# A change to a kernel

A Trainium2 kernel in raw Bass. Each change is traced through the code before it is run; then its result is given, and at the end why.

## The inputs

From the reference program:

~~~python
D_MODEL = 2048
BATCH = 1
SEQ = 256
DEPTH = 1
GDN_HEADS = 8
GDN_HEAD_DIM = 128
GDN_WIDTH = GDN_HEADS * GDN_HEAD_DIM
GDN_CONV = 4
GDN_CHUNK = 64
MOBA_HEADS = 8
MOBA_HEAD_DIM = 128
MOBA_WIDTH = MOBA_HEADS * MOBA_HEAD_DIM
MOBA_BLOCK = 256
MOBA_TOPK = 3
MOBA_Q_CHUNK = 16
REL_BUCKETS = 32
REL_MAX_DIST = 2048
D_FF = ((8 * D_MODEL // 3 + 255) // 256) * 256
PROJ_SPLITS = (GDN_WIDTH,) * 4 + (GDN_HEADS,) * 2 + (MOBA_WIDTH,) * 3 + (D_MODEL,) * 2
D_PROJ = sum(PROJ_SPLITS)
RMS_EPS = 1e-6
NEG_INF = -1e30
DEPTH_2 = 2
N_A = DEPTH_2 // 2
N_B = DEPTH_2 - N_A
A_QK_DIM = 128
A_V_DIM = 2 * A_QK_DIM
A_HEADS = D_MODEL // A_V_DIM
A_WIDTH = A_HEADS * A_V_DIM
B_HEAD_DIM = 128
B_HEADS = D_MODEL // B_HEAD_DIM
B_WIDTH = B_HEADS * B_HEAD_DIM
BLOCK = 128
NEG = -1e30
EPS = 1e-5
DN_ALPHA = (2.0 * DEPTH_2) ** 0.25
DN_BETA = (8.0 * DEPTH_2) ** -0.25
_drawn_inputs = setup_inputs
def setup_inputs(seed=0):
    out = dict(first_inputs(seed))
    for name, value in second_inputs(seed + 1).items():
        if name != "x":
            out[name + "_2"] = value
    return out
def setup_inputs(seed=0):
    import zlib
    import numpy as np
    out = dict(_drawn_inputs(seed))
    spreads = {}
    factors = {'q_norm_w': 4.722,
     'k_norm_w': 4.987,
     'b_mod_2': 5.634,
     'a_lam_q2_2': 2.698,
     'a_lam_k2_2': 8.0,
     'a_subln_g_2': 8.0,
     'kv_b_mod_2': 8.0}
    for name, (base, spread) in spreads.items():
        noise = np.random.default_rng([zlib.crc32(name.encode()), seed]).standard_normal(out[name].shape)
        drawn = base * np.exp(spread * noise) if base else spread * noise
        out[name] = __import__('jax').numpy.asarray(drawn.astype(out[name].dtype))
    for name, factor in factors.items():
        out[name] = (out[name] * factor).astype(out[name].dtype)
    return out
~~~

## The kernel

This version passes the check below. Parts that the changes do not touch are left out, as marked.

~~~python
import math
from contextlib import ExitStack
import numpy as np
import concourse.bass as bass
from concourse import mybir
F32 = mybir.dt.float32
F32R = mybir.dt.float32r
ALU = mybir.AluOpType
ACT = mybir.ActivationFunctionType
AX = mybir.AxisListType
ds = bass.ds
P = 128
# ... lines 13 to 19 left out
CHUNK = 64
# ... lines 21 to 24 left out
COLS = 512
SQ = 32
RING = 4
# ... lines 28 to 35 left out
IDENT, ONES, CAUSAL, DIST = 0, 128, 256, 384
# ... lines 37 to 40 left out
LEVEL_SIZES = [1, 2, 4, 8, 16, 32]
MIX_W, FFN_W, CONV_W = 0, 16, 32
QN_W, KN_W, C_VEC, B_MOD = 128, 129, 130, 146
KV_B, LAMS, LN_G, LN_B = 256, 288, 292, 308
# ... lines 45 to 50 stand in the diff
    keep = np.zeros((P, KEEP_ALL), np.float32)
    keep[:, IDENT:IDENT + P] = p == c
    keep[:, ONES:ONES + P] = 1.0
    keep[:, CAUSAL:CAUSAL + P] = np.where(c <= p, 0.0, NEG)
# ... lines 55 to 61 left out
    for n, s in enumerate(LEVEL_SIZES):
# ... lines 63 to 84 left out
def block_kernel(nc, x, norm_mix_w, w_in, conv_w, a_log, dt_bias, gdn_o_norm_w, q_norm_w, k_norm_w,
                 rel_bias, w_branch_gdn, w_branch_moba, w_out, norm_ffn_w, w_ffn_gate, w_ffn_up,
# ... lines 87 to 90 left out
    with ctx:
        at = [16512]
        def place(name, shape, dtype, offset=None):
            nbytes = 4 * int(np.prod(shape[1:]))
            if offset is None:
                offset = at[0]
# ... lines 97 to 104 stand in the diff
        modc = place("modc", [P, P], F32)
        small = place("small", [P, 464], F32)
        stage = place("stage", [P, 2, HALVES, COLS], F32)
        f_first = place("f_first", [P, H3, P], F32, at[0])
        gemv_w = place("gemv_w", [P, 2, COLS], F32)
        gemv_acc = place("gemv_acc", [P, COLS], F32)
# ... lines 111 to 117 stand in the diff
        def slot(name, n, shape, dtype=F32, extra=0):
            return place(name, shape, dtype, region + n * K8 + extra)
        conv_out = slot("conv_out", 0, [P, 3 * H1, T])
# ... lines 121 to 124 left out
        rows = slot("rows", 9, [P, 3, P], extra=1024)
        ws_hi = slot("ws_hi", 10, [P, KD, P], F32R)
        ws_lo = slot("ws_lo", 11, [P, KD, P], F32R)
        early = slot("early", 14, [P, EARLY_W], extra=0)
        HG = H1 // 2
        def half_slot(name, n, shape):
            return slot(name, 13 if n // 2 == 3 else 7 + n // 2, shape, extra=n % 2 * K8 // 2)
# ... lines 132 to 171 left out
        hid_lo = slot("hid_lo", 4, [P, KF, T], F32R, extra=KF * T * 4)
# ... lines 173 to 190 left out
        zf_sb = slot("zf_sb", 14, [P, 2, T], extra=6144)
        subln_bc = slot("subln_bc", 12, [P, T])
        dist = slot("dist", 13, [P, T])
        gate_bc = slot("gate_bc", 10, [P, D])
        gate_bias = slot("gate_bias", 11, [P, D])
        lng_bc = [slot(f"lng_bc{n}", (12, 4)[n], [P, D]) for n in range(2)]
# ... lines 197 to 203 stand in the diff
        stage_all = stage[:].rearrange("p a h c -> p (a h c)")
        queries_of = {"d": q_d, "f": q_f}
        outputs_of = {x: q[:].rearrange("p b t -> p (b t)") for x, q in queries_of.items()}
# ... lines 207 to 227 left out
        ident = keep[:, IDENT:IDENT + P]
        ones = keep[:, ONES:ONES + P]
        bank = [ctx.enter_context(nc.psum_tensor(f"bank{b}", [P, COLS], F32)) for b in range(8)]
        acc = (bank[0:2], bank[2:4])
        TURN, SPARE, MODB = 4, 6, 7
        spill = nc.dram_tensor("spill", (T, 8 * W1), F32).ap()
# ... lines 234 to 236 left out
        mods = nc.dram_tensor("mods", (MOD_COLS // P, P), F32).ap()
# ... lines 238 to 262 left out
        w_landed = [sem(f"w_landed{s}") for s in range(RING)]
        hi_done, lo_done, w_used = sem("hi_done"), sem("lo_done"), sem("w_used")
# ... lines 265 to 272 left out
        def signal(name):
            if name not in S:
                S[name] = sem(name)
            return S[name]
        PLAN = [
            ("qkv", 3, 16, 0), ("spill", 8, 16, 0), ("branch", D // COLS, 8, 2), ("w_out", 2, 16, 0),
            ("ffn", FF // COLS, 16, 2), ("down", 2, KF, 0),
# ... lines 280 to 285 stand in the diff
        MOD_FROM, MOD_PAUSE = {"qkv": 1}, {"spill": 6}
        class Product:
            pass
        CUT_AHEAD = {"qkv": 8, "branch": H1 // 2, "ffn": 8, "v2": 8, "o2": 8, "v3": 8, "k3": 8, "o3": 8}
        CUT_IN_BODY = {"branch": 2, "ffn": 2}
        products, unit0, body0, turn0, mod0, cut0 = {}, 0, 0, 0, 0, 0
        for name, bodies, units, turns in PLAN:
            pr = products[name] = Product()
            pr.bodies, pr.units, pr.unit0, pr.body0, pr.ahead0 = bodies, units, unit0, body0, turn0
            pr.turn0, pr.turns = turn0 + TURN_AHEAD.get(name, 0), turns
            pr.mods, pr.mod_from = MOD_IN.get(name, 0), MOD_FROM.get(name, 0)
            pr.mod0, pr.mod_pause = mod0 - pr.mod_from * pr.mods, MOD_PAUSE.get(name, bodies)
            pr.mod_kept = MOD_FIRST if mod0 >= MOD_FIRST else 0
            pr.cut_ahead0, pr.cut0 = cut0, cut0 + CUT_AHEAD.get(name, 0)
# ... lines 300 to 306 stand in the diff
        REST = MOD_REST // 2
        def without_mod(pr, i):
            return not pr.mods or (isinstance(i, int) and (i < pr.mod_from or i == pr.mod_pause))
        def mod_base(pr, i):
            return pr.mod0 - (pr.mods if isinstance(i, int) and i > pr.mod_pause else 0)
        def mod_part(pr, i, j, lag):
            part = pr.units // max(pr.mods, 1)
            return j // part if not without_mod(pr, i) and j % part == lag else None
        PACE = {"d": (3, 1, H2), "f": (3, 2, H3)}
        def heads_at(p, slot, lag):
            up, down, heads = PACE[p]
            return [h for h in range(heads) if 1 + up * h // down + lag == slot]
# ... lines 319 to 329 left out
        ROWS_APART = {"o2": 2, "o3": RING}
# ... lines 331 to 338 left out
        def _(sp):
# ... lines 340 to 344 left out
            def load(pr, i, j, w, pair, col):
                if not (isinstance(i, int) and pr.unit0 + i * pr.units + j < RING):
                    sp.wait_ge(lo_done, i * pr.units + (pr.unit0 + j - RING + 1))
                src = w[2 * P * pair:2 * P * (pair + 1), ds(col, COLS)].rearrange("(t p) n -> p t n", p=P)
                sp.dma_start(raw[:, j % RING], src).then_inc(w_landed[j % RING], 16)
# ... lines 350 to 358 left out
            def load_gemv(pr, i, j, w, col):
# ... lines 360 to 366 left out
                if not (isinstance(i, int) and (n + i * pr.mods) * KD + k < 2):
                    sp.wait_ge(gemv_step, i * (pr.mods * KD) + (n * KD + k - 1))
# ... lines 369 to 451 left out
        def _(pe):
            def turn(n, src, bank_read=None, banks=(TURN, TURN + 1)):
# ... lines 454 to 458 left out
                for f in range(2):
                    for th in range(HALVES):
                        ins = pe.transpose(b[:, f * T + th * P:f * T + (th + 1) * P], src(f, th), ident)
                ins.then_inc(turned, 1)
            def turn_all(n0, pairs, block_of, bank_read=None, banks=(TURN, TURN + 1)):
                for q in range(pairs):
                    def src(f, th, q=q):
                        return block_of(2 * q + f, th)
                    src.parity = (n0 + q) % 2
                    turn(n0 + q, src, bank_read and bank_read(q), banks)
# ... lines 469 to 476 left out
            def rows_apart(pr, i, x, hi, lo, units, late):
                for th in range(HALVES):
                    for u in range(units - late, units):
                        j = x * units + u
                        pe.wait_ge(lo_done, i * pr.units + (pr.unit0 + j + 1))
                        s = j % RING
                        o = acc[x][th][:]
# ... lines 484 to 492 stand in the diff
                        ins.then_inc(signal("upper_rows"), 1)
            def chunk(pr, i, x, hi, lo, units, between=None, cut_by=None, late=0):
                if not (isinstance(i, int) and pr.body0 + i == 0):
                    pe.wait_ge(drained[x], i * 2 + 2 * pr.body0)
                for u in range(units - late):
# ... lines 498 to 500 left out
                    pe.wait_ge(lo_done, i * pr.units + (pr.unit0 + j + 1))
                    s = j % RING
                    for t in range(2):
                        k = 2 * u + t
# ... lines 505 to 513 stand in the diff
                if late:
                    rows_apart(pr, i, x, hi, lo, units, late)
            def across_chunk(pr, i, x, hi, lo, between, cut_by=None):
                if not (isinstance(i, int) and pr.body0 + i == 0):
                    pe.wait_ge(drained[x], i * 2 + 2 * pr.body0)
                half = pr.units // 2
                for u in range(half):
                    j = x * half + u
                    if cut_by and j in cut_by:
                        pe.wait_ge(turn_free, cut_by[j])
                    pe.wait_ge(lo_done, i * pr.units + (pr.unit0 + j + 1))
                    s = j % RING
                    for t in range(2):
# ... lines 527 to 533 stand in the diff
                    ins.then_inc(w_used, 1)
                    between(j)
            def mod_sums(b, n0, chunks, col):
                lhs = gemv_sums[:, n0:n0 + chunks].rearrange("p n s -> p (n s)")
                return pe.matmul(bank[b][0:chunks * COLS // SQ, col:col + SQ], lhs, quads[:], start=True, stop=True)
            def first_mods():
                pe.wait_ge(gemv_cut, 2 * MOD_FIRST)
                mod_sums(MODB, 0, BATCH, 0)
                mod_sums(MODB, BATCH, BATCH, SQ)
                mod_sums(MODB, 2 * BATCH, MOD_FIRST - 2 * BATCH, 2 * SQ).then_inc(mod_sum, 1)
            def rest_of_mods():
                pe.wait_ge(gemv_cut, 2 * MOD_CHUNKS)
                mod_sums(PROBS_T, 0, REST, 0)
                mod_sums(PROBS_T, REST, REST, SQ).then_inc(mod_sum, 1)
# ... lines 548 to 563 left out
            pe.transpose(bank[SPARE][:, 3 * P:3 * P + KD], rows[0:KD, 0], ident[0:KD, 0:KD]).then_inc(signal("mix_sum"), 1)
# ... lines 565 to 610 left out
            def delta_net():
# ... lines 612 to 616 left out
                for at_ in range(2, NORM_SLOTS):
# ... lines 618 to 624 left out
                    for r in NORMED_AT.get(at_, ()):
                        if placed == 0:
                            pe.wait_ge(signal("over_roots"), 1)
                            pe.wait_ge(turn_free, products["branch"].ahead0)
# ... lines 629 to 650 left out
                n0 = products["branch"].ahead0
# ... lines 652 to 662 left out
                pe.wait_ge(turn_free, products["branch"].turn0)
# ... lines 664 to 699 left out
            def delta_group(hg):
# ... lines 701 to 761 left out
                def values(th):
                    for h in range(HG):
                        for q in range(2):
                            rr = rows_of_chunk(q)
                            ins = pe.matmul(bank[6][rr, h * P:(h + 1) * P], inv_t[rr, th, h], v_beta[rr, th, h], start=True,
                                            stop=True)
                    return ins
                values(0).then_inc(signal("u_sum"), 1)
                yield from rest(2)
                pe.wait_ge(signal("u_copied"), 2 * hg + 1)
                values(1).then_inc(signal("u_sum"), 1)
                yield from rest(2)
                for n in range(T // CHUNK):
                    th, r0 = n // 2, CHUNK * (n % 2)
# ... lines 776 to 798 left out
                    if n % 2:
                        o = [bank[6][:, h * P:(h + 1) * P] for h in range(HG)]
                        for h in range(HG):
                            for q in range(2):
                                r1 = rows_of_chunk(q)
# ... lines 804 to 859 left out
            turning_x("w_out", mix_hi, mix_lo, "ffn", last_mixed, mixed_cut)
            pr = products["ffn"]
            def ffn_body(i):
                first = isinstance(i, int) and i == 0
                def due(j):
                    if j == 1 and first:
                        last_x("w_out", "ffn")
# ... lines 867 to 869 left out
                chunk(pr, i, 1, u2_hi, u2_lo, pr.units // 2, due)
            ffn_body(0)
            with pe.Fori(1, pr.bodies) as i:
                ffn_body(i)
# ... lines 874 to 880 stand in the diff
                    turn_stage(pr, pr.bodies - 1, 1)
                    first_mods()
                if j == products["down"].units // 2 - 1:
                    mod_columns(0)
            turning_x("down", hid_hi, hid_lo, "v2", down_first, {KF // 2 - 2: pr.turn0 + pr.bodies * pr.turns})
# ... lines 886 to 892 left out
            def turn_probs(p, h, src):
# ... lines 894 to 896 left out
                for c in range(3):
                    ins = pe.transpose(bank[PROBS_T][:, c * P:(c + 1) * P], src[:, c * P:(c + 1) * P], ident)
# ... lines 899 to 946 left out
            pe.matmul(bank[SPARE][:, 128:130], ones, small[:, LAM:LAM + 2], start=True, stop=True).then_inc(
# ... lines 948 to 973 left out
            for i in range(2):
                def due(j, i=i):
# ... lines 976 to 980 left out
                    for c in range(4):
                        if i * products["v3"].units + j == S2_SLOTS[c]:
                            turn_x(products["k3"], c)
                plain_body("v3", i, s_hi, s_lo, due, {q: pr.ahead0 + q + 1 for q in range(8)} if i == 0 else None)
            pe.wait_ge(turn_free, products["k3"].turn0)
            for i in range(2):
                across_body("k3", i, s_hi, s_lo)
            def fcols_due(j):
                if j == 9:
                    pe.wait_ge(signal("f_ready"), 1)
                    for th in range(HALVES):
                        ins = pe.transpose(bank[SPARE][:, th * H3:(th + 1) * H3], zf_sb[0:H3, 0, th * P:(th + 1) * P],
                                           ident[0:H3, 0:H3])
                    ins.then_inc(signal("cols_sum"), 1)
            across_body("q3", 0, s2_hi, s2_lo)
            across_body("q3", 1, s2_hi, s2_lo, fcols_due)
            def out_turn_f(c):
                turn_outputs(products["o3"], "f", lambda o, f, th: o[:, f * T + th * P:f * T + (th + 1) * P], 1, c)
            gate_product("g3", "f", DH, 1, out_turn_f)
            second_out("o3", "f", out_turn_f)
# ... lines 1001 to 1005 left out
        def _(act):
            own = Chain(act, act_own)
            def split(pr, i, j):
# ... lines 1009 to 1016 stand in the diff
                for j in range(pr.units):
                    if between:
                        between(j)
                    if finish and j == pr.units - 2:
                        finish()
                    if not isinstance(i, int) or pr.unit0 + i * pr.units + RING + j < limit:
                        split(pr, i, j)
                    if j % half == half - 1 and not (finish and j == pr.units - 1):
                        act.wait_ge(w_used, i * pr.units + (pr.unit0 + j + 1))
# ... lines 1026 to 1028 left out
            def mod_rows_of(n0, chunks):
                return mods[n0 * 4:(n0 + chunks) * 4, :].rearrange("r (q c) -> (r q) c", c=SQ)
            def first_mods():
                act.wait_ge(mod_sum, 1)
                act.copy(gemv_row[:].rearrange("p b c -> p (b c)"), bank[MODB][:, 0:2 * SQ]).then_inc(mod_copied, 1)
                last = (MOD_FIRST - 2 * BATCH) * COLS // SQ
                act.copy(gemv_last[0:last], bank[MODB][0:last, 2 * SQ:3 * SQ]).then_inc(mod_copied, 1)
# ... lines 1036 to 1038 left out
                act.dma_start(mod_rows_of(2 * BATCH, MOD_FIRST - 2 * BATCH), gemv_last[0:last]).then_inc(mod_stored, 16)
            def rest_of_mods():
                rows_used = REST * COLS // SQ
                act.wait_ge(mod_sum, 2)
                act.copy(gemv_row[0:rows_used].rearrange("p b c -> p (b c)"), bank[PROBS_T][0:rows_used, 0:2 * SQ]).then_inc(
# ... lines 1044 to 1047 left out
            def hi_of_turn(n, parity, dst, scale_col=None, banks=(TURN, TURN + 1)):
                act.wait_ge(turned, n + 1)
                b = bank[banks[parity]]
                if scale_col is None:
                    act.copy(dst, b[:].rearrange("p (f t) -> p f t", f=2)).then_inc(turn_hi, 1)
# ... lines 1053 to 1064 left out
                act.wait_ge(x_in[th], 16)
                own.inc(act.activation(xn[:, th], xs[:, th], ACT.Square, accum_out=sm(SS + th)))
            own.wait()
# ... lines 1068 to 1074 stand in the diff
            act.wait_ge(signal("cols_set"), 1)
            for q in range(4):
                operand_high(q)
                if q < 3:
                    first_high(q + 1)
            def first_due(j):
# ... lines 1081 to 1083 left out
                if j == 6:
                    act.wait_ge(signal("ws_in"), 16)
                    act.wait_ge(signal("ws_zero"), 1)
                    act.copy(ws_hi[:, :, 0:H1], ws_raw[:, :, 0:H1])
                    act.copy(ws_hi[:, :, 32:32 + H1], ws_raw[:, :, H1:2 * H1]).then_inc(signal("ws_high"), 1)
# ... lines 1089 to 1091 left out
            def silu_conv(i, q):
                pr = products["qkv"]
# ... lines 1094 to 1130 left out
            def spill_drain(pr, i, x):
# ... lines 1132 to 1139 left out
                act.dma_start(halves(spill[:, first:first + COLS]), stage[:, x]).then_inc(out_sem, 16)
            four = "p (h c) -> p h c"
            def delta_net():
# ... lines 1143 to 1165 left out
                first, values = slice(0, 2 * H1), slice(2 * H1, 3 * H1)
# ... lines 1167 to 1197 left out
                n0 = products["branch"].ahead0
# ... lines 1199 to 1208 left out
                n0 = n0 + H1 // 2
                act.wait_ge(turn_free, n0)
                for q in range(H1):
                    act.wait_ge(turned, n0 + q + 1)
# ... lines 1213 to 1230 left out
            def copy_turned(p, h, dst):
# ... lines 1232 to 1234 left out
                act.copy(dst[:, h % 2], bank[PROBS_T][:, 0:3 * P]).then_inc(signal(p + "_turn_copied"), 1)
            def yb_high(h):
                act.wait_ge(signal("b_out"), h + 1)
                act.copy(yb_hi[:, h], bank[OUTS][:, 0:T]).then_inc(signal("yb_high"), 1)
# ... lines 1239 to 1244 left out
            def delta_group(hg):
# ... lines 1246 to 1257 left out
                act.copy(inv[hg][:], blocks(bank[5][:])).then_inc(signal("inv_copied"), 1)
                yield
                for lv in range(1, LV):
                    yield
                    act.wait_ge(signal("y_sum"), 5 * hg + lv)
                    act.copy(y_sb[:], blocks(bank[4][:])).then_inc(signal("y_copied"), 1)
# ... lines 1264 to 1266 left out
                for th in range(HALVES):
                    act.copy(chunk_columns(w_t[hg][:], th), blocks(bank[4 + th][:])).then_inc(
# ... lines 1269 to 1272 left out
                else:
# ... lines 1274 to 1276 left out
                    act.dma_start(z_sb[:], halves(spill[:, SPILL_Z:SPILL_Z + W1])).then_inc(signal("z_in"), 16)
                    act.dma_start(onorm_bc[:], bc_vector(gdn_o_norm_w[0])).then_inc(signal("onorm_in"), 16)
                yield from rest(6)
                for th in range(HALVES):
                    act.wait_ge(signal("o_sum"), 2 * hg + th + 1)
                    act.copy(o_gdn[:, HG * hg:HG * hg + HG, th], bank[6][:].rearrange(four, h=HG)).then_inc(
# ... lines 1283 to 1286 left out
            for i in range(pr.bodies):
# ... lines 1288 to 1291 left out
                body("spill", i, spill_drain, between)
            pr = products["branch"]
            def load_gates(i):
                act.wait_ge(signal("spilled" + "AB"[i % 2]), 16 * (products["spill"].bodies - 1 + i // 2))
                for x in range(2):
# ... lines 1297 to 1299 left out
                    act.dma_start(gates[:, :, first:first + COLS],
                                  halves(spill[:, SPILL_GATES + first:SPILL_GATES + first + COLS])).then_inc(
# ... lines 1302 to 1331 left out
            for i in range(2):
# ... lines 1333 to 1337 left out
                body("w_out", i, nothing, between)
            pr = products["ffn"]
# ... lines 1340 to 1354 left out
            def hidden_high(j, i):
                if j == 4:
                    his_of_stage(products["ffn"], i, 1, hid_hi)
            body("ffn", 0, silu_gate, norm_due)
            with act.Fori(1, pr.bodies - 1) as i:
                body("ffn", i, silu_gate, lambda j: hidden_high(j, i - 1))
            last = pr.bodies - 1
            body("ffn", last, silu_gate, lambda j: hidden_high(j, last - 1))
# ... lines 1363 to 1369 stand in the diff
            def v3_operand(q):
                pr, blocks = products["v3"], h_stage(q)
                if q % 2 and q > 1:
                    odd_block(q)
# ... lines 1374 to 1377 left out
                act.copy(s_hi[:, 2 * q:2 * q + 2], blocks).then_inc(turn_hi, 1)
            def odd_block(q):
                pr, blocks = products["v3"], h_stage(q)
# ... lines 1381 to 1388 left out
            for i in range(2):
                def between(j, i=i):
                    if i == 0 and j == 5:
                        first_mods()
                    if i == 0 and j == 9:
                        mod_rows_in(0)
# ... lines 1395 to 1406 left out
            def value_drain(pr, i, x):
                act.copy(v_sb[:, 0, ds(i * (2 * COLS) + x * COLS, COLS)], acc[x][0][:]).then_inc(drained[x], 1)
# ... lines 1409 to 1442 left out
            def out_copy(p, h, width):
                act.copy(outputs_of[p][:, 2 * h * width:2 * (h + 1) * width], bank[OUTS][:, 0:2 * width]).then_inc(
                    signal(p + "_out_copied"), 1)
            def copy_turned2(p, h):
# ... lines 1447 to 1449 left out
                act.copy(work_t[:, h % 2], bank[PROBS_T][:, 0:3 * P]).then_inc(signal(p + "_turn_copied"), 1)
# ... lines 1451 to 1477 left out
            act.activation(sm(LAM, 2), bank[SPARE][:, 128:130], ACT.Exp).then_inc(signal("lam_exp"), 1)
# ... lines 1479 to 1484 left out
            body("v2", 0, value_drain, last_h)
            body("v2", 1, value_drain)
# ... lines 1487 to 1492 left out
            def forget_weights(i, j):
                if i == 0 and j == 7:
                    act.wait_ge(signal("ws_in"), 32)
                    act.wait_ge(signal("ws_zero"), 2)
                    act.copy(ws2_hi[:, :, 0:H3], ws2_raw[:]).then_inc(signal("ws_high"), 1)
# ... lines 1498 to 1501 left out
            for i in range(2):
                def between(j, i=i):
# ... lines 1504 to 1509 left out
                    for c in range(4):
                        if i * products["v3"].units + j == S2_SLOTS[c] + 2:
                            high_of_h(2, 2 * c, s2_hi)
                            high_of_h(2, 2 * c + 1, s2_hi)
                body("v3", i, value_drain, between)
# ... lines 1515 to 1519 left out
            across_product("k3", k_t, 1.0)
# ... lines 1521 to 1525 left out
            across_product("q3", q_f, SCALE)
            gate_product("g3", "f", DH, 1, "o3")
            layer_tail("o3", "f", 1)
        @block.vector
        def _(dve):
            own = Chain(dve, dve_own)
# ... lines 1532 to 1538 stand in the diff
                part = pr.units // pr.mods
                m, k = j // part, j % part
                if k >= KD:
                    return
                n = mod_base(pr, i) + m
                c_k, w_k = c_act[:, k:k + 1], gemv_w[:, k % 2]
                dve.wait_ge(gemv_landed[k % 2], i * (pr.mods * 8 * KD) + (n * 8 * KD + 16 * (k // 2 + 1)))
                if k == 0:
                    if not (isinstance(i, int) and i * pr.mods + n == 0):
                        dve.wait_ge(gemv_cut, i * (pr.mods * 2) + 2 * n)
                    dve.tensor_scalar(gemv_acc[:], w_k, c_k, None, ALU.mult).then_inc(gemv_step, 1)
                    return
                dve.wait_ge(gemv_step, i * (pr.mods * KD) + (n * KD + k))
                dve.scalar_tensor_tensor(out=gemv_acc[:], in0=w_k, scalar=c_k, in1=gemv_acc[:], op0=ALU.mult,
                                         op1=ALU.add).then_inc(gemv_step, 1)
                if k == KD - 1:
                    dve.wait_ge(gemv_step, i * (pr.mods * KD) + (n * KD + KD))
                    dve.transpose(gemv_t[:], gemv_acc[:]).then_inc(gemv_cut, 1)
                    dve.wait_ge(gemv_cut, i * (pr.mods * 2) + (2 * n + 1))
                    if isinstance(i, int) and i * pr.mods + n == MOD_FIRST:
                        dve.wait_ge(mod_sum, 1)
                    dve.tensor_reduce(gemv_sums[:, ds(i * pr.mods + (n - pr.mod_kept), 1)].rearrange("p n s -> p (n s)"),
                                      gemv_t[:].rearrange("p (b c) -> p b c", c=SQ), AX.X, ALU.add).then_inc(gemv_cut, 1)
            def body(name, i, drain, between=None, limit=UNITS, finish=None):
                pr = products[name]
                half = pr.units // 2
                for j in range(pr.units):
# ... lines 1566 to 1573 left out
                    if j % half == half - 1:
                        dve.wait_ge(w_used, i * pr.units + (pr.unit0 + j + 1))
                        drain(pr, i, j // half)
            def lo_of_turn(n, parity, dst, hi, scale_col=None, banks=(TURN, TURN + 1)):
                dve.wait_ge(turn_hi, n + 1)
                b = bank[banks[parity]]
                if scale_col is None:
                    dve.tensor_tensor(dst, b[:].rearrange("p (f t) -> p f t", f=2), hi.bitcast(F32), ALU.subtract).then_inc(
                        turn_free, 1)
                    return
                for f in range(2):
                    ins = dve.scalar_tensor_tensor(out=dst[:, f], in0=b[:, f * T:(f + 1) * T],
                                                   scalar=cols[:, scale_col + f:scale_col + f + 1],
                                                   in1=hi[:, f].bitcast(F32), op0=ALU.mult, op1=ALU.subtract)
# ... lines 1588 to 1599 left out
            def scaled_x(c):
                part = slice(c * COLS, (c + 1) * COLS)
                for th in range(HALVES):
                    dve.tensor_scalar(xn[:, th, part], xs[:, th, part], sm(RR + th), None, ALU.mult).then_inc(
# ... lines 1604 to 1610 stand in the diff
            dve.tensor_copy(cols[:, 0:KD], bank[SPARE][:, 3 * P:3 * P + KD]).then_inc(signal("cols_set"), 1)
            dve.wait_ge(signal("root_x"), 1)
            own.link(dve.reciprocal(sm(RR, HALVES), sm(RR, HALVES)))
            scaled_x(0)
# ... lines 1615 to 1626 left out
            def first_due(j):
# ... lines 1628 to 1630 left out
                if j == 5:
                    dve.wait_ge(signal("cols_sum"), 1)
                    for n, r in enumerate(ROWS_USED):
                        first = 0 if n else KD
                        ins = dve.tensor_copy(cols[:, n * P + first:n * P + r], bank[SPARE][:, n * P + first:n * P + r])
                    ins.then_inc(signal("cols_set"), 1)
                    dve.wait_ge(signal("cols_set"), 2)
                if j == 6:
                    dve.wait_ge(signal("keep_in"), 16)
                    dve.tensor_reduce(quads[:], ident.rearrange("p (q c) -> p c q", c=SQ), AX.X, ALU.add).then_inc(
# ... lines 1641 to 1645 left out
                if j == 7:
                    dve.wait_ge(signal("ws_high"), 1)
                    dve.tensor_tensor(ws_lo[:, :, 0:H1], ws_raw[:, :, 0:H1], ws_hi[:, :, 0:H1].bitcast(F32), ALU.subtract)
                    dve.tensor_tensor(ws_lo[:, :, 32:32 + H1], ws_raw[:, :, H1:2 * H1], ws_hi[:, :, 32:32 + H1].bitcast(F32),
                                      ALU.subtract).then_inc(signal("ws_split"), 1)
            TAPS = 4
            def conv_pair(pr, i, q):
                x = q // 2
                dve.wait_ge(w_used, i * pr.units + (pr.unit0 + (x + 1) * pr.units // 2))
# ... lines 1655 to 1674 left out
            def decay_gates(j):
                if j == 7:
# ... lines 1677 to 1683 left out
                    dve.tensor_tensor(gates8[hd, 0], gates8[hd, 0], gates8[hd, 1], ALU.subtract).then_inc(
                        signal("softplus_arg"), 1)
                if j == 10:
# ... lines 1687 to 1693 left out
                    dve.tensor_tensor(gates8[hd, 3].rearrange("h (n c) -> h n c", c=CHUNK),
                                      by_chunk[:, :, CHUNK - 1:CHUNK].broadcast_to([H1, T // CHUNK, CHUNK]), by_chunk,
                                      ALU.subtract).then_inc(signal("g_summed"), 1)
# ... lines 1697 to 1715 left out
            def delta_net():
                yield from rest(3)
                placed = 0
                for at_ in range(3, NORM_SLOTS):
# ... lines 1720 to 1728 left out
                    if at_ == 13:
                        dve.wait_ge(signal("cols_sum"), 2)
                        dve.tensor_copy(small[:, GCOL:GCOL + 64], bank[SPARE][:, 0:64]).then_inc(signal("cols_set"), 1)
# ... lines 1732 to 1750 left out
                cut0, n0 = products["branch"].cut_ahead0, products["branch"].ahead0
# ... lines 1752 to 1755 left out
                dve.tensor_copy(rel_rows[0:H1, 0:T], bank[SPARE][0:H1, 0:T]).then_inc(signal("rel_ready"), 1)
# ... lines 1757 to 1805 left out
            def yb_low(h):
                dve.wait_ge(signal("yb_high"), h + 1)
                dve.tensor_tensor(yb_lo[:, h], bank[OUTS][:, 0:T], yb_hi[:, h].bitcast(F32), ALU.subtract).then_inc(
# ... lines 1809 to 1812 left out
            def delta_group(hg):
# ... lines 1814 to 1856 left out
                dve.tensor_tensor(inv_t[:], over_blocks(early[:, UNIT:UNIT + CHUNK]), l_level[:], ALU.subtract).then_inc(
# ... lines 1858 to 1865 left out
                def update(x, bk):
                    dve.tensor_tensor(x[:], x[:], blocks(bank[bk][:]), ALU.subtract).then_inc(signal("inv_updated"), 1)
# ... lines 1868 to 1889 left out
                for n in range(1, T // CHUNK):
# ... lines 1891 to 1894 left out
                    dve.tensor_tensor(v_new[rr, th], u_gdn[rr, th], bank[4][rr].rearrange(four, h=HG),
                                      ALU.subtract).then_inc(signal("v_new"), 1)
# ... lines 1897 to 1942 left out
            body("branch", 0, branch_drain, first_branch)
            with dve.Fori(1, pr.bodies - 1) as i:
                body("branch", i, branch_drain, lambda j: mixed_low(j, i - 1))
            body("branch", products["branch"].bodies - 1, branch_drain,
# ... lines 1947 to 1987 left out
            def mod_columns(n):
                r0, r1 = ((0, 48), (48, 128))[n]
# ... lines 1990 to 2011 left out
            def block_low(q):
                dve.wait_ge(turn_hi, products["v3"].cut_ahead0 + q + 1)
                dve.tensor_tensor(s_lo[:, 2 * q:2 * q + 2], h_stage(q), s_hi[:, 2 * q:2 * q + 2].bitcast(F32),
                                  ALU.subtract).then_inc(turn_free, 1)
# ... lines 2016 to 2024 left out
            def h_low(pr, q, hi, lo):
                dve.wait_ge(turn_hi, pr.cut_ahead0 + q + 1)
                dve.tensor_tensor(lo[:, 2 * q:2 * q + 2], stage[:, q % 2, 0].rearrange("p (f t) -> p f t", f=2),
                                  hi[:, 2 * q:2 * q + 2].bitcast(F32), ALU.subtract).then_inc(turn_free, 1)
            pr = products["down"]
            for i in range(2):
                def between(j, i=i):
# ... lines 2032 to 2035 left out
                    for c in chunks_due(pr, i, j):
                        h_pair(products["v2"], 0, 2 * c)
                        h_pair(products["v2"], 0, 2 * c + 1)
                    for c in chunks_due(pr, i, j - 2):
                        h_low(products["v2"], 2 * c, s_hi, s_lo)
                        h_low(products["v2"], 2 * c + 1, s_hi, s_lo)
                body("down", i, add_to_x, between)
            def plain(name, drain):
                with dve.Fori(0, products[name].bodies) as i:
                    body(name, i, drain)
            def across(dst, scale):
                def across_drain(pr, i, x):
                    dve.tensor_scalar(dst[:, ds(i * 8 + 4 * x + 2, 2)], acc[x][1][:].rearrange("p (f t) -> p f t", f=2),
                                      scale, None, ALU.mult).then_inc(drained[x], 1)
                return across_drain
            def value_drain(pr, i, x):
                dve.tensor_copy(v_sb[:, 1, ds(i * (2 * COLS) + x * COLS, COLS)], acc[x][1][:]).then_inc(drained[x], 1)
            def residual_drain(pr, i, x, ths=range(HALVES)):
# ... lines 2054 to 2061 left out
                layer, chunk = int(pr is products["o3"]), 2 * i + x
# ... lines 2063 to 2070 left out
            def layer_tail(name, p, layer, extra=None):
# ... lines 2072 to 2090 left out
                def last_of_x():
# ... lines 2092 to 2101 left out
                    dve.wait_ge(w_used, pr.unit0 + pr.bodies * pr.units)
# ... lines 2103 to 2158 left out
            def decayed(h):
# ... lines 2160 to 2165 left out
                dve.scalar_tensor_tensor(out=s[:, P:3 * P], in0=b[:, P:3 * P], scalar=sm(FCOL + H3 + h), in1=f_rows[:, h],
                                         op0=ALU.add, op1=ALU.subtract).then_inc(signal("f_biased"), 1)
# ... lines 2168 to 2222 left out
            body("v2", 0, value_drain, last_h)
            body("v2", 1, value_drain)
# ... lines 2225 to 2227 left out
            def o2_due(i, j):
# ... lines 2229 to 2234 left out
                if i == 0 and j == 9:
                    dve.wait_ge(signal("ws_high"), 2)
                    dve.tensor_tensor(ws2_lo[:, :, 0:H3], ws2_raw[:], ws2_hi[:, :, 0:H3].bitcast(F32), ALU.subtract).then_inc(
                        signal("ws_split"), 1)
            layer_tail("o2", "d", 0, o2_due)
            o2 = products["o2"]
# ... lines 2241 to 2246 left out
            for i in range(2):
# ... lines 2248 to 2271 left out
                body("v3", i, value_drain, between)
# ... lines 2273 to 2276 left out
            dve.tensor_tensor(zf_sb[0:H3, 0], zf_sb[0:H3, 1], zf_sb[0:H3, 0], ALU.subtract).then_inc(signal("forget_arg"), 1)
# ... lines 2278 to 2324 left out
~~~

## The check

Each version is built for the chip and then run in the instruction-level simulator with its race detector on. The run must end, and the outputs must be finite and agree with the reference within bounds. A version can fail by a data race, a semaphore race, a deadlock, NaN or inf, wrong values, a read of memory that it has not written, or a refusal by the build. The simulator fills memory that was never written with NaN and refuses most reads of bytes that still belong to an earlier tile. The race detector takes semaphore waits and drains, with what follows from them, as order. Queue order serves between TensorE's matmuls and transposes, except in the row-tile case below; on another engine it does not order a compute instruction's write after an earlier compute instruction's read, whatever the distance. It also counts as data races, when nothing orders them, two engines on one PSUM bank and 32-partition quadrant, reads included; two matmuls from different row tiles of one tiling mode into one bank and quadrant; and two Pool instructions in which different Q7 cores both read or both write the same 16 partitions, the cores being counted from each operand's start partition. A wait on an engine's compute instruction covers its earlier compute instructions. Most reads of SBUF or PSUM bytes last written under another tensor's name are refused, padding included.

## Change 1, to the kernel above

~~~diff
--- before.py
+++ after.py
@@ -45,6 +45,8 @@
 MODS = (6144, 6144, 4096)
 MOD_COLS = sum(MODS)
 MOD_FIRST, MOD_REST = 22, 10
+RING_AT = (0, 192, 256, 448, 512, 704)
+RING_SLACK = 768
 def shape_constants():
     p = np.arange(P)[:, None]
     c = np.arange(P)[None, :]
@@ -97,8 +99,11 @@
                 at[0] += (nbytes + 31) // 32 * 32
             return nc.alloc_sbuf_tensor_at(name, list(shape), dtype, offset=offset)
         raw = place("raw", [P, RING, 2, COLS], F32)
-        w_hi = place("w_hi", [P, RING, 2, COLS], F32R)
-        w_lo = place("w_lo", [P, RING, 2, COLS], F32R)
+        rings = at[0]
+        RING_BYTES = 4 * RING * 2 * COLS
+        w_hi = [place(f"w_hi{n}", [P, RING, 2, COLS], F32R, rings + d) for n, d in enumerate(RING_AT)]
+        w_lo = [place(f"w_lo{n}", [P, RING, 2, COLS], F32R, rings + RING_BYTES + d) for n, d in enumerate(RING_AT)]
+        at[0] = rings + 2 * RING_BYTES + RING_SLACK
         xs = place("xs", [P, HALVES, D], F32)
         keep = place("keep", [P, KEEP_W], F32)
         cols = place("cols", [P, 3 * P], F32)
@@ -111,7 +116,6 @@
         gemv_t = place("gemv_t", [P, COLS], F32)
         gemv_sums = place("gemv_sums", [P, MOD_FIRST, COLS // SQ], F32)
         gemv_row = place("gemv_row", [P, 2, SQ], F32)
-        gemv_last = place("gemv_last", [P, SQ], F32)
         quads = place("quads", [P, SQ], F32)
         region = at[0]
         K8 = 8 * 1024
@@ -197,7 +201,8 @@
         lnb_bc = [slot(f"lnb_bc{n}", (13, 5)[n], [P, D]) for n in range(2)]
         ln_tmp = [slot(f"ln_tmp{n}", (4, 12)[n], [P, HALVES, D]) for n in range(2)]
         x_last = slot("x_last", 6, [P, HALVES, D])
-        mod_rows = slot("mod_rows", 14, [P, P], extra=8192)
+        mod_rows = (slot("mod_rows0", 2, [P, P], extra=4096), slot("mod_rows1", 14, [P, P], extra=6144))
+        gemv_last = slot("gemv_last", 1, [P, SQ])
         ln_junk = stage[:].rearrange("p a h c -> p (a h c)")[:, 1024:1024 + 2 * T]
         def h_stage(q):
             return stage[:, q % 2, q // 2 % 2].rearrange("p (f t) -> p f t", f=2)
@@ -280,6 +285,8 @@
             ("v2", 2, 16, 0), ("k2", 2, 16, 0), ("q2", 2, 16, 0), ("g2", 2, 16, 0), ("o2", 2, 16, 0),
             ("v3", 2, 16, 0), ("k3", 2, 16, 0), ("q3", 2, 16, 0), ("g3", 2, 16, 0), ("o3", 2, 16, 0),
         ]
+        RING_OF = {"qkv": 0, "spill": 1, "branch": 1, "w_out": 1, "ffn": 1, "down": 1, "v2": 1, "k2": 2, "q2": 2,
+                   "g2": 3, "o2": 3, "v3": 3, "k3": 4, "q3": 4, "g3": 5, "o3": 5}
         TURN_AHEAD = {"qkv": 8, "branch": H1 // 2 + H1, "ffn": 8, "v2": 8, "o2": 8, "v3": 8, "k3": 8, "o3": 8}
         GEMV_LAG = 5
         MOD_IN = {"qkv": 1, "spill": 1, "w_out": 1, "ffn": 1, "down": 2, "v2": 1, "k2": 1, "q2": 1}
@@ -300,7 +307,12 @@
             cut0 = pr.cut0 + bodies * CUT_IN_BODY.get(name, 0)
             unit0, body0, turn0 = unit0 + bodies * units, body0 + bodies, pr.turn0 + bodies * turns
             mod0 += (bodies - pr.mod_from - (name in MOD_PAUSE)) * pr.mods
+            pr.ring = RING_OF[name]
         UNITS = unit0
+        def ring_ahead(pr, i, j):
+            unit = pr.unit0 + i * pr.units + j + RING if isinstance(i, int) else -1
+            later = [p for p in products.values() if p.unit0 > pr.unit0 and unit >= p.unit0]
+            return (later[-1], unit - later[-1].unit0) if later else (pr, RING)
         MOD_CHUNKS = MOD_COLS // COLS
         assert mod0 == MOD_CHUNKS and MOD_FIRST + MOD_REST == MOD_CHUNKS
         BATCH = P * SQ // COLS
@@ -484,9 +496,9 @@
                         for t in range(2):
                             k = 2 * u + t
                             xh, xl = hi[:, k, th * P:(th + 1) * P], lo[:, k, th * P:(th + 1) * P]
-                            pe.matmul(o, xh, w_hi[:, s, t], start=(k == 0), stop=False)
-                            pe.matmul(o, xh, w_lo[:, s, t], start=False, stop=False)
-                            ins = pe.matmul(o, xl, w_hi[:, s, t], start=False, stop=(k == 2 * units - 1))
+                            pe.matmul(o, xh, w_hi[pr.ring][:, s, t], start=(k == 0), stop=False)
+                            pe.matmul(o, xh, w_lo[pr.ring][:, s, t], start=False, stop=False)
+                            ins = pe.matmul(o, xl, w_hi[pr.ring][:, s, t], start=False, stop=(k == 2 * units - 1))
                         if th == 1:
                             ins.then_inc(w_used, 1)
                     if th == 0:
@@ -505,9 +517,9 @@
                         for th in range(HALVES):
                             o = acc[x][th][:]
                             xh, xl = hi[:, k, th * P:(th + 1) * P], lo[:, k, th * P:(th + 1) * P]
-                            pe.matmul(o, xh, w_hi[:, s, t], start=(k == 0), stop=False)
-                            pe.matmul(o, xh, w_lo[:, s, t], start=False, stop=False)
-                            ins = pe.matmul(o, xl, w_hi[:, s, t], start=False, stop=(k == 2 * units - 1))
+                            pe.matmul(o, xh, w_hi[pr.ring][:, s, t], start=(k == 0), stop=False)
+                            pe.matmul(o, xh, w_lo[pr.ring][:, s, t], start=False, stop=False)
+                            ins = pe.matmul(o, xl, w_hi[pr.ring][:, s, t], start=False, stop=(k == 2 * units - 1))
                     ins.then_inc(w_used, 1)
                     if between:
                         between(j)
@@ -527,7 +539,7 @@
                         k = 2 * u + t
                         for f in range(4):
                             o = acc[x][f // 2][:, f % 2 * T:(f % 2 + 1) * T]
-                            wh, wl = w_hi[:, s, t, f * P:(f + 1) * P], w_lo[:, s, t, f * P:(f + 1) * P]
+                            wh, wl = w_hi[pr.ring][:, s, t, f * P:(f + 1) * P], w_lo[pr.ring][:, s, t, f * P:(f + 1) * P]
                             pe.matmul(o, wh, hi[:, k], start=(k == 0 and f % 2 == 0), stop=False)
                             pe.matmul(o, wh, lo[:, k], start=False, stop=False)
                             ins = pe.matmul(o, wl, hi[:, k], start=False, stop=(k == 2 * half - 1 and f % 2 == 1))
@@ -874,7 +886,7 @@
             def mod_columns(n):
                 r0, r1 = ((0, 48), (48, 128))[n]
                 pe.wait_ge(signal("mod_rows_in"), 16 * (n + 1))
-                pe.transpose(bank[SPARE][:, 0:r1 - r0], mod_rows[0:r1 - r0, :], ident[0:r1 - r0, 0:r1 - r0]).then_inc(
+                pe.transpose(bank[SPARE][:, 0:r1 - r0], mod_rows[n][0:r1 - r0, :], ident[0:r1 - r0, 0:r1 - r0]).then_inc(
                     signal("modc_sum"), 1)
             def down_first(j, pr=pr):
                 if j == 3:
@@ -1009,8 +1021,10 @@
                 n0 = pr.unit0 + RING + j
                 s = j % RING
                 act.wait_ge(w_landed[s], i * (4 * pr.units) + 16 * (n0 // RING + 1))
-                act.wait_ge(w_used, i * pr.units + (n0 - RING + 1))
-                act.copy(w_hi[:, s], raw[:, s]).then_inc(hi_done, 1)
+                ahead, unit = ring_ahead(pr, i, j)
+                moved = ahead.ring != pr.ring and unit < RING - 1
+                act.wait_ge(w_used, i * pr.units + (n0 - RING + (2 if moved else 1)))
+                act.copy(w_hi[ahead.ring][:, s], raw[:, s]).then_inc(hi_done, 1)
             def body(name, i, drain, between=None, limit=UNITS, finish=None):
                 pr = products[name]
                 half = pr.units // 2
@@ -1068,7 +1082,7 @@
             root(0, sm(SS, HALVES), sm(RR, HALVES), 1.0 / D, E6, "root_x")
             def first_high(j):
                 act.wait_ge(w_landed[j], 16)
-                act.copy(w_hi[:, j], raw[:, j]).then_inc(hi_done, 1)
+                act.copy(w_hi[0][:, j], raw[:, j]).then_inc(hi_done, 1)
             def operand_high(q):
                 hi_of_turn(q, q % 4, u_hi[:, 2 * q:2 * q + 2], MIX_W + 2 * q, FIRST_BANKS)
             first_high(0)
@@ -1363,7 +1377,7 @@
             def mod_rows_in(n):
                 r0, r1 = ((0, 48), (48, 128))[n]
                 act.wait_ge(mod_stored, (48, 80)[n])
-                act.dma_start(mod_rows[0:r1 - r0, :], mods[r0:r1, :]).then_inc(signal("mod_rows_in"), 16)
+                act.dma_start(mod_rows[n][0:r1 - r0, :], mods[r0:r1, :]).then_inc(signal("mod_rows_in"), 16)
             def high_of_h(n, q, hi):
                 act.wait_ge(signal("h_block"), (0, 8, 12)[n] + q + 1)
                 act.copy(hi[:, 2 * q:2 * q + 2], stage[:, q % 2, 0].rearrange("p (f t) -> p f t", f=2)).then_inc(turn_hi, 1)
@@ -1532,7 +1546,8 @@
             def split(pr, i, j):
                 s = j % RING
                 dve.wait_ge(hi_done, i * pr.units + (pr.unit0 + RING + j + 1))
-                dve.tensor_tensor(w_lo[:, s], raw[:, s], w_hi[:, s].bitcast(F32), ALU.subtract).then_inc(lo_done, 1)
+                ring = ring_ahead(pr, i, j)[0].ring
+                dve.tensor_tensor(w_lo[ring][:, s], raw[:, s], w_hi[ring][:, s].bitcast(F32), ALU.subtract).then_inc(lo_done, 1)
             def gemv(pr, i, j):
                 if without_mod(pr, i):
                     return
@@ -1604,7 +1619,7 @@
                         signal("xn_ready"), 1)
             def first_low(j):
                 dve.wait_ge(hi_done, j + 1)
-                dve.tensor_tensor(w_lo[:, j], raw[:, j], w_hi[:, j].bitcast(F32), ALU.subtract).then_inc(lo_done, 1)
+                dve.tensor_tensor(w_lo[0][:, j], raw[:, j], w_hi[0][:, j].bitcast(F32), ALU.subtract).then_inc(lo_done, 1)
             def operand_low(q):
                 lo_of_turn(q, q % 4, u_lo[:, 2 * q:2 * q + 2], u_hi[:, 2 * q:2 * q + 2], MIX_W + 2 * q, FIRST_BANKS)
             dve.wait_ge(signal("mix_sum"), 1)
~~~

### Trace

1. Hunks in order.
 - Constants: `RING_AT`, `RING_SLACK = 768`.
 - SBUF: six `w_hi[n]` and six `w_lo[n]` overlap at `rings + d` and `rings + RING_BYTES + d`.
 - `gemv_last` leaves the bump area for slot 1. `mod_rows` becomes a pair, in slot 2 (+4096) and slot 14 (+6144).
 - `RING_OF` gives every product a ring; `ring_ahead` picks the ring of the unit being prepared.
 - PE: three matmul bodies read `w_hi[pr.ring]` and `w_lo[pr.ring]`; `mod_columns` reads `mod_rows[n]`.
 - ACT: `split` writes `w_hi[ahead.ring]` and may wait one `w_used` further; `first_high` uses ring 0; `mod_rows_in` writes `mod_rows[n]`.
 - DVE: `split` and `first_low` use the chosen ring.

2. Layout. `RING_BYTES` is 4*4*2*512 = 16384, and one slot is 4096 bytes. `w_hi[5]` covers 704 to 17088 and `w_lo[5]` covers 17088 to 33472. The reserved area is 32768 + 768 = 33536, so the last ring fits. Within one ring hi and lo touch without overlap. The bump area grows by 768 - 128 = 640 bytes, while `mod_rows` gives up the 512 bytes at slot 15. The full total cannot be formed from the printed lines. Growth is 128 bytes at most if that slot was the end of the region.

3. Does a moved slot overwrite weights still in use? Take `qkv` to `spill`, d 0 to 192. `qkv` has 3 bodies of 16 units, so `spill` has `unit0` 48. At i=2, j=12, `unit = 0 + 32 + 12 + 4 = 48`, and `ring_ahead` returns `spill`, unit 0. New hi slot 0 covers 192 to 4288, touching old slot 0 and the first 192 bytes of old slot 1. The wait is `i*16 + n0 - 4 + 2` = 32 + 14 = 46, meaning old units 44 and 45 are finished. That covers both slots. Units 1 and 2 are alike.

4. Unit 3 (j=15) waits for 48, every old unit. New hi slot 3 covers 12480 to 16576, touching the first 192 bytes of old `w_lo` slot 0, which unit 44 finished with. New lo slots follow `hi_done`, which follows the same ACT wait, so DVE's writes are ordered after PE's reads of the old slots. No overwrite race opens at a switch made this way.

5. Can the further wait deadlock? ACT at j=14 waits for local unit 15. The lo halves of units 13 to 15 were prepared up to four units earlier, and SP's load of a slot waits on `lo_done`, not on this new split. The operand work PE may await inside those units is partly left out, but no printed line makes PE's unit j+1 need the split being delayed.

6. The moved small tensors. `first_mods` on ACT runs in `down` body 0 at j=5, after splits that waited for `down` units, hence after `ffn`. `gemv_last[0:last]` is written by `act.copy` and then stored from the same rows. `mod_rows_in(n)` waits for `mod_stored` and fills exactly the rows that `mod_columns(n)` transposes after `mod_rows_in`. The first part, 48 rows, and the second, 80 rows, each have their own writer under the new name. Which tenants own slots 1 and 2 at that time is in left-out lines. DMA and PE operands are ordinary SBUF fp32, legal for both engines.

7. Does `ring_ahead` choose the next ring at every switch? Its first line is `unit = ... if isinstance(i, int) else -1`. With a loop variable, `unit` is -1, `later` is empty, and the result is `(pr, RING)`. A dynamic body therefore always prepares its own product's ring, including the last four units of its last trip, which belong to the next product.

8. Test on the printed dynamic loops. On ACT, `ffn` peels its first and last bodies; on DVE, `branch` does. Both lie inside ring 1, so their dynamic trips are harmless. `v2` is called as `body("v2", 0, ...)` and `body("v2", 1, ...)`, so `v2` to `k2` is static. `v3` runs under `for i in range(2)`, so `v3` to `k3` is static too.

9. The remaining switches are `q2` to `g2` (ring 2 to 3) and `q3` to `g3` (4 to 5). DVE has the helper `plain`: `with dve.Fori(0, products[name].bodies) as i: body(name, i, drain)`, whose companion `across` builds the drains for these transposed products. No body is peeled. After `body("v2", 1, value_drain)` only lines 2225 to 2227 are left out before `o2_due`. Those three lines have to drive `k2`, `q2` and `g2`. A static two-trip loop for `q2` would take two of them by itself, so a one-line `plain` call for `q2` is the strong inference. The call itself is not printed.

10. Follow `q2` under `plain`. In trip i=1, j=12 prepares global unit `q2.unit0 + 32`, which is `g2` unit 0. DVE evaluates `ring = ring_ahead(pr, i, j)[0].ring` = 2 and writes `w_lo[2][:, 0]` from `w_hi[2][:, 0]`. The same happens for j=13, 14 and 15. If ACT is static there, it wrote `w_hi[3][:, 0]`, bytes 448 to 4544 of the hi area, while DVE reads `w_hi[2]`, bytes 256 to 4352: from 448 on, these were last written under another name. If ACT is dynamic too, it wrote ring 2 and DVE's read is consistent.

11. In the dynamic case PE at `g2` unit 0 passes `lo_done` and reads `w_hi[3][:, 0, 0]` and `w_lo[3][:, 0, 0]`. Neither has a writer under ring 3's names for units 0 to 3; the first `g2` split writes unit 4. The bytes still belong to ring 2, so the read is refused. Both branches end in a refused read. The semaphores match as before, so no hang comes sooner.

12. Weighing. The static switches hold up, through the `+ 2` wait. The fault is at the first switch that leaves a dynamic loop, `q2` to `g2`: the fallback of -1 keeps the old ring, and a reader then meets another tensor's bytes on every schedule. It rests on the inferred use of `plain`, so some doubt remains. The forecast is a refused read of bytes that belong to another tensor.

Verdict before the run: it reads memory that it has not written, or goes out of bounds (chance of passing: 27 in 100).

### Result

The version read memory that it had not written, or went out of bounds.

~~~text
RuntimeError: Attempt to read data for sbuf tensor w_hi2_52 (id: 9) accessed memory that's potentially conflicting with
  - w_hi3_53 (line 100, 
~~~

## Trying a fix

Step 10 found this fault: `w_hi2_52` is the ring DVE's `split` reads, `w_hi3_53` the one ACT likely wrote under a static index; the message is cut after "line 100,". The repair gives `plain` integer trips, so `ring_ahead` sees each switch, likely `q3` to `g3` too.

~~~diff
--- before.py
+++ after.py
@@ -2057,5 +2057,5 @@
                 body("down", i, add_to_x, between)
             def plain(name, drain):
-                with dve.Fori(0, products[name].bodies) as i:
+                for i in range(products[name].bodies):
                     body(name, i, drain)
             def across(dst, scale):
~~~

With integer trips `ring_ahead` returns `g2` for the last four splits of `q2`, so DVE reads and writes ring 3, as PE later does. Counts of `lo_done` and `gemv_step` stay equal, and chunk 22 falls in `down`, so no wait is added to the later gemv. The remaining risks are a left-out loop that also crosses a switch, and the later switches and `mod_rows[1]`, which the stopped run likely never reached. Chance of passing: 80 in 100.

The patched version passed the check.

The pass confirms that integer trips in `plain` cure the refused read, with no wait added. The call of `plain` for `q2` stands in left-out lines. That `plain` drives `q2` follows from the two runs, since the message names rings 2 and 3 and the patch alters `plain` alone. The patched version was not run on a chip. It gives up the `Fori` for every product that `plain` drives, in exchange for unrolled code. Peeling the last trip, as `branch` does, is another place to mend, untested.

## Why change 1 failed

The check's text gives the rule that most reads of bytes last written under another tensor's name are refused. Before change 1 the `Fori` in `plain` was protected by having one `w_hi` and one `w_lo` for all products.

A chip would be harmed by the code's own arithmetic: 192 bytes are 48 floats, so the residual would subtract a hi value 48 places away and land in ring 2's `w_lo`, displaced from where PE reads. Not run on a chip.

The trace in hindsight. The forecast was right. Step 7 decided it, by showing that a loop variable makes `ring_ahead` keep the old ring; step 10 carried it to `q2` and `g2`. Step 9 inferred the `plain` call for `q2`, which is left out, and the pass of the patch bears it out; step 10 left ACT's loop open. The message fits the first branch of step 10, with ACT on ring 3 and DVE on ring 2; the second branch, followed in step 11, did not occur. Step 9 also listed the `q3` to `g3` switch; the patched version shows no such fault there. Steps 5 and 6 kept left-out lines open; the patched version's pass bears out their conclusions in the simulator.

To carry over. When a buffer's choice comes to depend on the trip number through `isinstance(i, int)`, check on each engine separately whether the loop that prepares the next product's first units has Python integers or a `Fori` variable.
